# A change to a kernel

A Trainium2 kernel in raw Bass. Each change is traced through the code before it is run; then its result is given, and at the end why.

## The inputs

From the reference program:

~~~python
D_MODEL = 1024
BATCH = 1
SEQ = 512
DEPTH = 2
N_MIXERS = 2
MIX_WIDTH = D_MODEL
X_WIDTH = D_MODEL // 4
N_X_HEADS = 4
X_HEAD_DIM = X_WIDTH // N_X_HEADS
SEQ_MIX_WIDTH = MIX_WIDTH - X_WIDTH
LIN_HEAD_DIM = 128
N_LIN_HEADS = SEQ_MIX_WIDTH // LIN_HEAD_DIM
CONV_WIDTH = 4
CHUNK = 64
SB_HEAD_DIM = 64
N_SB_HEADS = SEQ_MIX_WIDTH // SB_HEAD_DIM
SB_BLOCK = 128
N_MEM = 256
D_FF = 4 * D_MODEL
EPS = 1e-6
N_A_LAYERS = (DEPTH + 1) // 2
N_B_LAYERS = DEPTH // 2
IN_A = 4 * SEQ_MIX_WIDTH + 2 * N_LIN_HEADS + X_WIDTH
IN_B = 3 * SEQ_MIX_WIDTH + X_WIDTH
DEPTH_2 = 1
MEM_LEN = 256
POOL_WIDTH = D_MODEL // 2
POOL_WINDOWS = (2, 4, 8, 16)
POOL_GROUPS = len(POOL_WINDOWS)
POOL_GROUP_WIDTH = POOL_WIDTH // POOL_GROUPS
DIFF_HEADS = 4
DIFF_HEAD_DIM = 64
DIFF_V_DIM = 2 * DIFF_HEAD_DIM
Q_WIDTH = DIFF_HEADS * 2 * DIFF_HEAD_DIM
ATTN_WIDTH = DIFF_HEADS * DIFF_V_DIM
MIX_WIDTH_2 = POOL_WIDTH + ATTN_WIDTH
Q_BLOCK = 128
ROPE_THETA = 10000.0
CROSS_HEADS = 4
NORM_EPS = 1e-6
def setup_inputs(seed=0):
    out = dict(first_inputs(seed))
    for name, value in second_inputs(seed + 1).items():
        if name != "x":
            out[name + "_2"] = value
    return out
def setup_inputs(seed=0):
    import zlib
    import numpy as np
    out = dict(_drawn_inputs(seed))
    spreads = {}
    factors = {'mem_norm': 3.485,
     'dt_bias_a': 8.0,
     'g_mix_2': 8.0,
     'pool_scale_2': 8.0,
     'lambda_q1_2': 8.0,
     'lambda_k1_2': 8.0,
     'lambda_q2_2': 4.113,
     'lambda_k2_2': 8.0,
     'g_subln_2': 34.511,
     'g_cross_2': 8.0,
     'g_mem_2': 8.0,
     'g_mlp_2': 16.411,
     'g_final_2': 8.03}
    for name, (base, spread) in spreads.items():
        noise = np.random.default_rng([zlib.crc32(name.encode()), seed]).standard_normal(out[name].shape)
        drawn = base * np.exp(spread * noise) if base else spread * noise
        out[name] = jnp.asarray(drawn.astype(out[name].dtype))
    for name, factor in factors.items():
        out[name] = (out[name] * factor).astype(out[name].dtype)
    return out
~~~

## The kernel

This version passes the check below. Parts that the changes do not touch are left out, as marked.

~~~python
import numpy as np
import concourse.bass as bass
from concourse import mybir
from contextlib import ExitStack
F32 = mybir.dt.float32
F32R = mybir.dt.float32r
ALU = mybir.AluOpType
ACT = mybir.ActivationFunctionType
AX = mybir.AxisListType
P = 128
S = 512
D = 1024
# ... lines 13 to 37 left out
R0 = {name: u - KEY_UNITS * (u > KEYS) for name, u in U0.items()}
# ... lines 39 to 63 left out
SB_ALL = 1280
# ... lines 65 to 70 left out
emptied_act emptied_dve eps first0 first1 first2 first3 gate_silu gated gc_mm hh hi hi0 hl kb kq_mm kr_mm kv_t kv_tr l2sq
# ... lines 72 to 74 left out
df_b rows_in rows_tr rq rs rsc rv sb_z sb_half sb_keep sb_beta sb_first sb_scan sb_w sb_t sb_at sb_o
# ... lines 76 to 80 left out
def program(nc, ws, xt_in, memt_in, memt2_in, par_in, con_in, rope_in, rcnt_in, out):
    ctx = ExitStack()
    with ctx:
        def sb(name, shape, dt=F32, scope=ctx, align=32):
            return scope.enter_context(nc.sbuf_tensor(name, shape, dt, align_bytes=align))
        sems = {}
# ... lines 87 to 133 left out
        PS = ctx.enter_context(nc.psum_tensor("PS", [P, 8, 512], F32))
        PSF = PS[:, :, :].rearrange("p b n -> p (b n)")
# ... lines 136 to 177 left out
        with ExitStack() as sc:
# ... lines 179 to 183 left out
            KEEP0 = sb("KEEP0", [P, SB_ALL + 4], scope=sc)
            ABUF = sb("ABUF", [P, SB_ALL], scope=sc)
# ... lines 186 to 201 left out
        YF = Y[:, :, :].rearrange("p k n -> p (k n)")
# ... lines 203 to 209 left out
        KEEP = [KEEP0[:, 0:SB_ALL + 1], YF[:, SB_ALL:2 * SB_ALL + 1]]
        BETA = [YF[:, 0:SB_ALL], YF[:, 2 * SB_ALL + 4:3 * SB_ALL + 4]]
        AWT = ABUF
        FIRST = SQ[:, :, :].rearrange("p k n -> p (k n)")[:, 0:513]
        DP0 = [YF[:, 0:SB_ALL], HIGH_END[:, 0:SB_ALL]]
        DP1 = LOW_END[:, 0:SB_ALL]
        HEAD_SQ = [t[:, SB_ALL:SB_ALL + S] for t in (YF, HIGH_END, LOW_END)] + [SQ[:, 3, :]]
# ... lines 217 to 253 left out
        def blk(ap, b, n=P):
            return ap[:, b * n:(b + 1) * n]
        def blocks(ap):
            return ap.rearrange("p (b n) -> p b n", b=NB)
        def lin(base, step, i):
            return base if i is None else i * step + base
        def bc_blocks(ap):
            return ap.unsqueeze(1).to_broadcast([P, NB, P])
        def per_block(ap):
            return ap.unsqueeze(2).to_broadcast([P, NB, P])
        def segments(name):
            u, n = R0[name], NU[name]
            head = n if n <= 6 or name.endswith("mlp") else 2 + n % 2
            out_ = [(u + r, None) for r in range(head)]
            if head < n:
                out_.append((u + head, (n - head) // 2))
            return out_
        def run_phase(eng, name, fn):
            for u, pairs in segments(name):
                if pairs is None:
                    fn(u, None, 0)
                else:
                    with eng.Fori(0, pairs) as i:
                        fn(u, i, 2)
                        fn(u + 1, i, 2)
        def emptied(kind, u, j, i=None, step=0):
            return lin(EMPTIED[kind][u] + j + 1, 2 * step, i)
        def early_bank(u, t):
            return PS[:, 7 * t if u == 0 else u, (0 if u == 0 else t * UC):(UC if u == 0 else (t + 1) * UC)]
        SQ_BASE = {name: 8 * n for n, name in enumerate(SUMS)}
        ADDS = [6 if name in ("A.post", "A.post2", "B.post", "B.post2", "final") else 7 for name in SUMS]
        ADD_BASE = [sum(ADDS[:n]) for n in range(len(SUMS) + 1)]
        NORMS = [n for n in SUMS if n != "mem"]
        def score_at(c, b):
            return DF_OFF[b] + (0 if c == 0 else 256 if b == 1 else 1536)
        def sums_done(n):
            return SUMS.index(n) + 1
        def bcast_done(n):
            return NORMS.index(n) + 1
        def copies_done(n):
            return sum(1 for x in NORMS[:bcast_done(n)] if x not in POSTS)
        def split_done(q, k):
            return 8 * SPLITS.index(q) + k + 1
        def added(m):
            return ADD_BASE[m // 8] + max(m % 8, 1)
        def mlp_tiles(L):
            return (UPH, UPL, HH, HL) if L == 2 else (HH, HL, UPH, UPL)
        def head_bank(h):
            return 4 * (h % 2) + (2 if h < 2 else 0)
        POSTS = ["A.post", "A.post2", "B.post", "B.post2"]
        KEY_FIRST, KEY_EARLY = 2, 3
        PAIRED = ("A.mlp", "B.qk", "B.mlp", "C.u")
        VIDX = {"C.v": 0}
        MEM_BANKS = ((4, 7), (3, 7))
        GATE_PLACES = {"scores": 0, "turn": 8, "weigh": 12, "every": 5}
        VALUE_PLACES = {"scores": 1, "turn": 16, "weigh": 24, "every": 10}
        STICK_PLACES = (62,)
# ... lines 311 to 317 stand in the diff
            wide, narrow = SB_ROWS[c][0][1], SB_ROWS[c][1][1]
            return (0, wide)[x] if h == 0 else (wide + 2 * narrow, wide + narrow)[x]
        def sb_at(c, h, t, j):
            return row_at(c, h, 0 if t == SB_ROWS[c][0][0] else 1) + j * P
        block = ctx.enter_context(nc.Block())
        @block.sync
        def _(sp):
            for k in range(0, KD, 2):
                sp.dma_start(STG[0][:, k:k + 2, :].rearrange("p k n -> p (k n)"),
                             ws[0, :, k * UC:(k + 2) * UC]).then_inc(sems[f"first{k // 2}"], 16)
            sp.dma_start(STG[1][:, :, :].rearrange("p k n -> p (k n)"), ws[1]).then_inc(sems["load1"], 16)
            sp.dma_start(XT[:, 0:4, :], xt_in[:, 0:4, :]).then_inc(sems["x_in0"], 16)
            sp.wait_ge(sems["lo"], 1)
            sp.dma_start(STG[0][:, :, :].rearrange("p k n -> p (k n)"), ws[2]).then_inc(sems["load0"], 16)
            sp.dma_start(CON[:, :], con_in).then_inc(sems["const_in"], 16)
            sp.wait_ge(sems["lo"], 2)
            sp.dma_start(STG[1][:, :, :].rearrange("p k n -> p (k n)"), ws[3]).then_inc(sems["load1"], 16)
            sp.dma_start(XT[:, 4:8, :], xt_in[:, 4:8, :]).then_inc(sems["x_in1"], 16)
            sp.dma_start(PAR[:, P:NPAR], par_in[:, P:NPAR]).then_inc(sems["par_in"], 16)
            for first, end, skip in ((2, KEYS // 2, 0), (KEYS // 2, RING // 2, KEY_UNITS)):
                with sp.Fori(first, end) as i:
                    for j in range(2):
                        sp.wait_ge(sems["lo"], lin(j - 1, 2, i))
                        sp.dma_start(STG[j][:, :, :].rearrange("p k n -> p (k n)"),
                                     ws[bass.ds(i * 2 + (j + skip), 1)].rearrange("a p n -> p (a n)"))\
                            .then_inc(sems[f"load{j}"], 16)
            for k in range(KD):
                sp.wait_ge(sems["out_ready"], k + 1)
                sp.dma_start(out[k * P:(k + 1) * P, :], Y[:, k, :]).then_inc(sems["out_dma"], 16)
            sp.wait_ge(sems["out_dma"], 16 * KD)
        @block.gpsimd
        def _(pool):
            pool.memset(EPST[:, :], EPS).then_inc(sems["eps"], 1)
            pool.memset(ONE1[:, :], 1.0).then_inc(sems["eps"], 1)
            for e in range(2):
                pool.memset(CONV_IN[e][:, 0:3], 0.0).then_inc(sems["cb_zero"], 1)
            def sum_squares(name, n=S):
                base = SQ_BASE[name]
                a0 = ADD_BASE[SUMS.index(name)]
                for k in range(1, ADDS[SUMS.index(name)] + 1):
                    pool.wait_ge(sems["sq"], base + k + 1)
                    if k == 1:
                        if a0:
                            pool.wait_ge(sems["ss"], SUMS.index(name))
                        pool.tensor_tensor(SQA[:, 0:n], SQ[:, base % 4, 0:n], SQ[:, (base + 1) % 4, 0:n],
                                           ALU.add).then_inc(sems["sqa"], 1)
                    else:
                        pool.wait_ge(sems["sqa"], a0 + k - 1)
                        pool.tensor_tensor(SQA[:, 0:n], SQA[:, 0:n], SQ[:, (base + k) % 4, 0:n],
                                           ALU.add).then_inc(sems["sqa"], 1)
            def split_lo(u):
                place = PAIRED.index([name for name in PAIRED if R0[name] + 1 == u][0])
                pool.wait_ge(sems["hi0"], KD // 2 + 1 + place)
                pool.wait_ge(sems["lo"], u)
                pool.tensor_tensor(WL[u % 2][:, 0:4, :], STG[u % 2][:, 0:4, :], WH[u % 2][:, 0:4, :].bitcast(F32), ALU.subtract)
                pool.wait_ge(sems["hi"], u + 1)
                pool.tensor_tensor(WL[u % 2][:, 4:8, :], STG[u % 2][:, 4:8, :], WH[u % 2][:, 4:8, :].bitcast(F32), ALU.subtract)\
# ... lines 375 to 446 left out
            for t in range(8):
                pool.wait_ge(sems["emptied_dve"], emptied("dve", R0["C.qk"] + t // 2, t % 2))
# ... lines 449 to 466 left out
        def _(pe):
            I_ = con("ident")
# ... lines 469 to 491 left out
            def spread_tokens(name, nt=NB):
                pe.wait_ge(sems["rsc"], sums_done(name))
                for b in range(nt):
                    last = pe.transpose(PS[:, 4, b * P:(b + 1) * P], RSC[:, b:b + 1].to_broadcast([P, P]), I_)
                last.then_inc(sems["bc"], 1)
            def wait_bank(u, j, i=None, step=0):
                if u >= 2:
                    kind = KIND[u - 2]
                    pe.wait_ge(sems[f"emptied_{kind}"], emptied(kind, u - 2, j, i, step))
            def product(u, i, step, xh, xl, split=None, between=None, tiles=2, ready="hl", halfway=None, beside=None,
# ... lines 502 to 510 left out
                if split is not None:
                    wait_bank(u, 0, i, step)
                    wait_bank(u, 1, i, step)
                    for n, k in enumerate(order):
# ... lines 515 to 627 left out
            def value_rows(u, beside):
                s, r = u % 2, u - R0["B.v"]
                pe.wait_ge(sems["lo"], u + 1)
                for t in range(NB):
                    p = 2 * r + t // 2
                    if t % 2 == 0 and p == 0:
                        pe.wait_ge(sems["emptied_dve"], emptied("dve", R0["B.qk"] + 5, 0))
                    elif t % 2 == 0 and p < 3:
                        pe.wait_ge(sems["emptied_dve"], emptied("dve", R0["B.memq"], p - 1))
                    elif t % 2 == 0 and p < 5:
                        pe.wait_ge(sems["emptied_act"], emptied("act", R0["B.v"] + (p - 3) // 2, (p - 3) % 2))
# ... lines 639 to 649 left out
            def memory_beside(a, q, k, v, places, ready):
# ... lines 651 to 660 left out
                def turn(i):
# ... lines 662 to 666 left out
                    for b in range(2):
                        for m in range(MB):
                            last = pe.transpose(PS[:, tbank, m * MEM + b * P:m * MEM + (b + 1) * P],
                                                HALF[i % 2][:, b * MEM + m * P:b * MEM + (m + 1) * P], I_)
# ... lines 671 to 689 left out
            def cross_attention(q, k, v):
                chunks = 2
                def scores(h):
                    e = h % 2
                    if h != 1:
                        pe.wait_ge(sems["emptied_dve"], emptied("dve", R0["C.cq"] + (2 if h == 0 else 3), 1))
                    if h >= 2:
                        pe.wait_ge(sems["ma_exp"], 4 * (8 + h - 1))
                    for b in range(NB):
                        for c in range(chunks):
                            last = mm(PSF[:, (4 * e) * 512 + b * MEM:(4 * e) * 512 + (b + 1) * MEM], blk(q(h, c), b), k(h, c),
                                      c == 0, c == chunks - 1)
                    last.then_inc(sems["ma_s"], 1)
                def turn(h):
                    e = h % 2
                    pe.wait_ge(sems["ma_p"], 16 + h + 1)
                    for b in range(NB):
                        for m in range(MB):
                            last = pe.transpose(PS[:, head_bank(h) + m, b * P:(b + 1) * P],
                                                PROB[e][:, b * MEM + m * P:b * MEM + (m + 1) * P], I_)
# ... lines 710 to 726 left out
            def turn_values(name):
                def fn(r):
                    for j in range(2):
                        t = 2 * r + j
                        vi = VIDX[name] + t
                        pe.wait_ge(sems["emptied_dve"], emptied("dve", R0[name] + r, j))
                        if vi >= 2:
                            pe.wait_ge(sems["vrow"], vi - 1)
                        for b in range(NB):
                            last = pe.transpose(PS[:, 5 + t % 2, b * P:(b + 1) * P], blk(Y[:, t % 2, :], b), I_)
# ... lines 737 to 786 left out
            def delta_net():
# ... lines 788 to 793 left out
                def key_rows(n, bank):
                    for b in range(NB):
                        last = pe.transpose(PS[:, bank, b * P:(b + 1) * P], blk(head(6, n), b), I_)
                    last.then_inc(sems["kr_mm"], 1)
                def value_rows_of(n, bank):
                    for b in range(NB):
                        last = pe.transpose(PS[:, bank, b * P:(b + 1) * P], blk(head(12, n), b), I_)
# ... lines 801 to 960 left out
                pe.wait_ge(sems["emptied_dve"], emptied("dve", R0["A.gate"] + 2, 1))
# ... lines 962 to 973 left out
                pe.wait_ge(sems["osq"], 3 * g + 6)
                for e in range(3):
                    for b in range(NB):
                        last = mm(PS[:, bank, NB * e + b:NB * e + b + 64], blk(KDC[e], b), con("ones")[:, 0:64], True, True)
                last.then_inc(sems["oss"], 1)
            def norm_rows(n, bank):
                pe.wait_ge(sems["ors"], n // 3 + 1)
                for b in range(NB):
                    c = NB * (n % 3) + b
                    last = pe.transpose(PS[:, bank, b * P:(b + 1) * P], NRM[:, 1, c:c + 1].to_broadcast([P, P]), I_)
                last.then_inc(sems["ob_mm"], 1)
            def norms_beside(n):
                if n == 0:
                    pe.wait_ge(sems["t1"], 3)
                    norm_sums(1, 4)
                if n == 1:
                    norm_rows(3, 3)
                    norm_rows(4, 4)
                if n == 2:
                    pe.wait_ge(sems["gated"], 1)
                    norm_rows(5, 5)
            def out_beside_norms(u, order):
                def step_k(v, j, n):
                    k, bank = order[n], PS[:, 2 * (v % 2) + j, :]
                    wh, wl = WH[v % 2][:, k, j * P:(j + 1) * P], WL[v % 2][:, k, j * P:(j + 1) * P]
                    mm(bank, wh, HH[:, k, :], n == 0, False)
                    mm(bank, wh, HL[:, k, :], False, False)
                    last = mm(bank, wl, HH[:, k, :], False, n == KD - 1)
                    if n == KD - 1:
                        last.then_inc(sems["tile"], 1)
                pe.wait_ge(sems["lo"], u + 2)
                for n in range(KD):
                    pe.wait_ge(sems["hl"], split_done("A.mix", n))
                    step_k(u, 0, n)
                    step_k(u, 1, n)
                    step_k(u + 1, 0, n)
                    norms_beside(n)
                for n in range(KD):
                    step_k(u + 1, 1, n)
                for v in range(u + 2, u + NU["A.out"]):
                    product(v, None, 0, HH, HL)
            def stick_scores(n):
                g, c = n // 2, n % 2
                if n:
                    pe.wait_ge(sems["sb_beta"], n)
                for h, bank in ((0, 1), (1, 2), (0, 0), (1, 1)):
                    if (h, bank) == (1, 1):
                        pe.wait_ge(sems["sb_half"], n + 1)
                    hs = slice(64 * h, 64 * h + 64)
                    for x, (t, w) in enumerate(SB_ROWS[c]):
                        o = row_at(c, h, x)
                        a, b = max(o, 512 * bank), min(o + w, 512 * bank + 512)
                        if a < b:
                            last = mm(PSF[:, SB_SCORES + a:SB_SCORES + b], QB[hs, g, t * P:(t + 1) * P], KB[hs, g, a - o:b - o],
                                      True, True, skip_group_check=True)
                    if (h, bank) == (0, 1):
                        last.then_inc(sems["sb_half"], 1)
# ... lines 1031 to 1047 stand in the diff
                        pe.wait_ge(sems["hl"], split_done("B.mix", g))
                    for i, (t, j) in enumerate(SB_BLOCKS[c]):
                        for h in range(2):
                            o = sb_at(c, h, t, j)
                            last = mm(PS[64 * h:64 * h + 64, SB_OUT[g % 2], t * P:(t + 1) * P], VB[:, g, j, 64 * h:64 * h + 64],
                                      AWT[:, o:o + P], i == 0 and c == 0, j == t, skip_group_check=True)
                    last.then_inc(sems["sb_o"], 1)
                for n in range(12):
                    if n + 1 < 12:
                        stick_scores(n + 1)
                    if n:
                        apply(n - 1)
                    turn(n)
                apply(11)
            def layer_c_mixer():
                def scores(h):
                    if h:
                        pe.wait_ge(sems["df_exp"], 8 * h)
                    for c, b in ((0, 1), (1, 3), (0, 3), (1, 2), (0, 2), (1, 0), (0, 0), (1, 1)):
                        if b == 1 and c:
                            pe.wait_ge(sems["df_b"], h + 1)
                        last = mm(PSF[:, score_at(c, b):score_at(c, b) + DF_WID[b]], QC[64 * c:64 * c + 64, h, b * P:(b + 1) * P],
                                  KC[64 * c:64 * c + 64, h, 0:DF_WID[b]], True, True)
                        if b == 1:
                            last.then_inc(sems["df_s" if c else "df_b"], 1)
                def pooled(g):
                    pe.wait_ge(sems["pool_z"], g + 1)
                    if g >= 2:
                        pe.wait_ge(sems["mixed"], g - 1)
                    mm(PS[:, 6 + g % 2, :], par("w_pool", g * P, P), UT[:, g, 16:16 + S], True, True).then_inc(sems["pool_mm"], 1)
                def memory_part(r, t):
                    u = R0["C.mem"] + r
                    s, c = u % 2, slice(t * P, (t + 1) * P)
                    out = PS[:, 5, t * UC:(t + 1) * UC]
                    if t == 0:
                        pe.wait_ge(sems["lo"], u + 1)
                        if r:
                            pe.wait_ge(sems["emptied_act"], emptied("act", u - 1, 1))
                    for k in range(KD):
                        if r == t == 0:
                            pe.wait_ge(sems["hl"], split_done("mem2", k))
                        mm(out, MH2[:, k, c], WH[s][:, k, :], k == 0, False)
                        mm(out, ML2[:, k, c], WH[s][:, k, :], False, False)
                        last = mm(out, MH2[:, k, c], WL[s][:, k, :], False, k == KD - 1)
                    last.then_inc(sems["tile"], 1)
                def turn(h, r):
                    n = 3 * h + r
                    if n:
                        pe.wait_ge(sems["df_at"], n)
                    for j in ((0,), (1, 3), (2,))[r]:
                        for b in range(j, NB):
                            o = SB_OFF[j] + (b - j) * P - 512 * r
                            last = pe.transpose(PS[:, 7, o:o + P], DP0[h % 2][:, DF_OFF[b] + j * P:DF_OFF[b] + (j + 1) * P], I_)
                    last.then_inc(sems["df_tr"], 1)
                def apply(h, r):
                    pe.wait_ge(sems["df_at"], 3 * h + r + 1)
                    if h and r == 0:
# ... lines 1105 to 1110 left out
                def last_gates(u):
                    pe.wait_ge(sems["lo"], u + 1)
                    for j in range(2):
# ... lines 1114 to 1120 left out
                        if j == 0:
                            pe.wait_ge(sems["rope_done"], 8)
                            pe.wait_ge(sems["emptied_dve"], emptied("dve", u - 1, 1))
# ... lines 1124 to 1139 left out
                for h in range(3):
                    pe.wait_ge(sems["df_a"], 4 * h + 4)
                    if h == 0:
                        pe.wait_ge(sems["emptied_dve"], emptied("dve", ug + 3, 1))
# ... lines 1144 to 1154 left out
            def out_between_heads(u, apply):
                def turn_last(r):
                    for j in ((0,), (1, 3), (2,))[r]:
                        for b in range(j, NB):
                            o = SB_OFF[j] + (b - j) * P - 512 * r
                            last = pe.transpose(PS[:, (7, 2, 3)[r], o:o + P],
                                                DP0[1][:, DF_OFF[b] + j * P:DF_OFF[b] + (j + 1) * P], I_)
# ... lines 1162 to 1178 left out
                def head_factors(h):
                    for b in range(NB):
                        last = pe.transpose(PS[:, HEAD_FACTORS[h], b * P:(b + 1) * P],
                                            COEF[:, NB * h + b:NB * h + b + 1].to_broadcast([P, P]), I_)
                    last.then_inc(sems["df_bc"], 1)
                pe.wait_ge(sems["emptied_act"], emptied("act", R0["C.mem"] + 3, 1))
# ... lines 1185 to 1211 left out
            def turn_keys(L):
                pe.wait_ge(sems["emptied_act"], emptied("act", R0["AB"[L] + ".mem"], 1))
                for f in range(2):
                    for t in range(MB):
                        last = pe.transpose(PS[:, 5 + L, f * MEM + t * P:f * MEM + (t + 1) * P], KR[L][:, t, f * P:(f + 1) * P], I_)
# ... lines 1217 to 1229 left out
            def beside_gate(n):
# ... lines 1231 to 1238 left out
                if n == 0:
                    pe.wait_ge(sems["emptied_dve"], emptied("dve", R0["A.bg"], 1))
                    for b in range(NB):
                        last = pe.transpose(PS[:, 5, b * 12:(b + 1) * 12], blk(BGT[0:12, :], b), I_[0:12, 0:12])
# ... lines 1243 to 1246 left out
                if n == 4:
# ... lines 1248 to 1250 left out
                    for ty in range(3):
                        last = pe.transpose(PS[0:64, 5, P + ty * P:2 * P + ty * P], ROWS_IN[:, ty, :], I_)
                    last.then_inc(sems["rows_tr"], 1)
            memory_a = memory_beside(0, lambda h: MQ[(h % 2) * 64:(h % 2) * 64 + 64, h // 2, :],
                                     lambda h: KT_MEM[0][(h % 2) * 64:(h % 2) * 64 + 64, h // 2, :],
                                     lambda h, m: V_MEM[0][:, m, h * 64:h * 64 + 64], GATE_PLACES,
                                     lambda: pe.wait_ge(sems["emptied_dve"], emptied("dve", R0["A.memq"], 1)))
# ... lines 1258 to 1268 left out
            memory_b = memory_beside(1, lambda h: MQB[(h % 2) * 64:(h % 2) * 64 + 64, h // 2, :],
                                     lambda h: KT_MEM[1][(h % 2) * 64:(h % 2) * 64 + 64, h // 2, :],
                                     lambda h, m: V_MEM[1][:, m, h * 64:h * 64 + 64], VALUE_PLACES,
                                     lambda: pe.wait_ge(sems["emptied_dve"], emptied("dve", R0["B.memq"], 1)))
# ... lines 1273 to 1298 left out
        def _(act):
            def A(o, i, f, **kw):
                return act.activation(o, i, f, **kw)
# ... lines 1302 to 1335 left out
            def units(name, norm=None, evac=None, behind=None, post=None):
                def fn(u, i, step):
                    first = u == R0[name] and i is None
                    if post and u == R0[name] + NU[name] - 1:
# ... lines 1340 to 1346 left out
                        A(Y[:, KD - 1, :], bank, ACT.Copy).then_inc(sems["emptied_act"], 1)
# ... lines 1348 to 1363 left out
            def memory_unit(u, dst, norm=None):
# ... lines 1365 to 1368 left out
                for t in range(MB):
                    act.wait_ge(sems["tile"], 2 * u + t + 1)
                    A(dst(t), PS[:, 2 * (u % 2) + t, 0:UC], ACT.Copy, scale=RSC[:, t:t + 1]).then_inc(sems["emptied_act"], 1)
                if not norm:
                    split_hi(u + 2)
            def mlp(L):
# ... lines 1375 to 1378 left out
                def up(u, i, step, t, j, q):
                    act.wait_ge(sems["emptied_dve"], emptied("dve", u, j, i, step))
# ... lines 1381 to 1400 left out
                for r in range(4):
# ... lines 1402 to 1406 left out
                    for k in (2 * r, 2 * r + 1):
                        act.wait_ge(sems["emptied_dve"], emptied("dve", ub + 28 + r, k % 2))
# ... lines 1409 to 1430 left out
            def out_tile(name, sums):
                def evac(u, i, step, j):
# ... lines 1433 to 1436 left out
                    A(Y[:, k, :], bank, ACT.Copy).then_inc(sems["emptied_act"], 1)
# ... lines 1438 to 1466 left out
            def cross_attention(scale):
                def soft(h):
# ... lines 1469 to 1472 left out
                    for b in range(NB):
                        A(PROB[e][:, b * MEM:(b + 1) * MEM], PSF[:, 2048 * e + b * MEM:2048 * e + (b + 1) * MEM], ACT.Exp,
                          scale=scale, bias=MST[:, e, 1, b:b + 1], accum_out=MST[:, e, 2, b:b + 1]).then_inc(sems["ma_exp"], 1)
                def turned(h):
# ... lines 1477 to 1480 left out
                    A(PROBT[e], PSF[:, head_bank(h) * 512:head_bank(h) * 512 + 1024], ACT.Copy).then_inc(sems["ma_pt"], 1)
# ... lines 1482 to 1499 left out
            def delta_net():
# ... lines 1501 to 1531 left out
                def solved(g):
                    for e in range(3):
                        n = 3 * g + e
                        act.wait_ge(sems["u_mm"], 2 * n + 1)
                        A(QKV[:, 12 + n, :], PS[:, e, :], ACT.Copy).then_inc(sems["u_sb"], 1)
                def outputs():
                    for e in range(3):
                        act.wait_ge(sems["o_mm"], e + 1)
                        A(QKV[:, e, :], PS[:, 5 + e, :], ACT.Copy).then_inc(sems["osq"], 1)
                def squares(g):
                    for e in range(3):
                        act.wait_ge(sems["o_mm" if g else "osq"], 3 * g + e + 1)
                        A(KDC[e], PS[:, 5 + e, :] if g else QKV[:, e, :], ACT.Square).then_inc(sems["osq"], 1)
                def roots(g):
                    act.wait_ge(sems["ow"], g + 1)
                    A(NRM[:, 0, :], NRM[:, 0, :], ACT.Sqrt, scale=1.0 / P).then_inc(sems["ort"], 1)
                decay(0)
                split_hi(R0["A.out"] + 1)
                act.wait_ge(sems["sc_dve"], 8)
                A(RQK[:, 6:12, :].rearrange("p t b -> p (t b)"), SMALL[:, 6, :], ACT.Sqrt).then_inc(sems["late_in"], 1)
                for lv in range(1, 6):
                    for e in range(3):
                        copies(0, lv, e)
                    if 3 <= lv <= 4:
                        values(lv - 3)
                    for t in ((), (), (0, 1), (2,), (3,), (4, 5))[lv]:
                        gate(t)
                last_level(0)
                values(2)
                act.preload_act_table_set("natural_log_exp_and_others")
                solved(0)
                outputs()
                decay(1)
                squares(0)
                A(WARM[:, :], EPST[:, :], ACT.Sqrt)
                for lv in range(1, 6):
                    for e in range(3):
                        copies(1, lv, e)
                    if lv == 3:
                        roots(0)
                    if lv >= 4:
                        values(lv - 1)
                last_level(1)
                values(5)
                solved(1)
                act.wait_ge(sems["u_mm"], 12)
                act.wait_ge(sems["ma_out"], 4)
                for n, k in enumerate((6, 7, 0, 1, 2)):
                    if n >= 2:
                        act.wait_ge(sems["gated0"], n - 1)
                    mix_hi("A.mix", k, QKV[:, k, :] if k < NT else CX[:, k - NT, :])
                squares(1)
                roots(1)
                for k in (3, 4, 5):
                    act.wait_ge(sems["gated"], k - 2)
                    mix_hi("A.mix", k, QKV[:, k, :])
            def stick_parts(n):
# ... lines 1589 to 1605 stand in the diff
                        stick_parts(n + 1)
                    stick_turned(n)
                    if n == 2:
                        for k in (6, 7):
                            mix_hi("B.mix", k, MO[:, k - NT, :])
                    if n % 2 == 0 and n >= 2:
                        pair_out(n // 2 - 1)
                    if n == 10:
                        split_hi(R0["B.out"] + 1)
                pair_out(NT - 1)
            def pair_out(g):
                act.wait_ge(sems["sb_o"], 2 * g + 2)
                A(HH[:, g, :], PS[:, SB_OUT[g % 2], :], ACT.Copy).then_inc(sems["hh"], 1)
            def values(name, dst):
                def fn(r):
                    for j in range(2):
                        t = 2 * r + j
                        act.wait_ge(sems["vtr"], VIDX[name] + t + 1)
                        A(dst[:, t, :, :].rearrange("p b n -> p (b n)"), PS[:, 5 + t % 2, :], ACT.Copy).then_inc(sems["vrow"], 1)
                return fn
            def value_units(name, dst):
                turned = values(name, dst)
                for r in range(NU[name]):
                    if r:
                        turned(r - 1)
                    split_hi(R0[name] + r + 2)
                turned(NU[name] - 1)
            act.dma_start(PAR[:, 0:P], par_in[:, 0:P]).then_inc(sems["gains_in"], 16)
            for k in range(0, KD, 2):
                act.dma_start(MX[:, k:k + 2, :], memt_in[:, k:k + 2, :]).then_inc(sems[f"mem_in{k // 2}"], 16)
            act.wait_ge(sems["eps"], 2)
            A(WARM[:, :], EPST[:, :], ACT.Sqrt)
            act.wait_ge(sems["gains_in"], 16)
            for k in range(0, KD, 2):
                act.wait_ge(sems[f"first{k // 2}"], 16)
                A(WH[0][:, k:k + 2, :], STG[0][:, k:k + 2, :], ACT.Copy).then_inc(sems["hi"] if k == KD - 2 else sems["hi0"], 1)
                act.wait_ge(sems[f"mem_in{k // 2}"], 16)
                for kk in (k, k + 1):
                    A(MH[:, kk, :], MX[:, kk, :], ACT.Copy, scale=par("mem_norm", kk)).then_inc(sems["hh"], 1)
            split_hi_half(1, 0)
            split_hi_half(1, 1)
            def memory_squares(k0, k1):
                for k in range(k0, k1):
                    square("mem", k, MX[:, k, :], MEM)
            def stream_hi(k0, k1):
                act.wait_ge(sems[f"x_in{k0 // 4}"], 16)
                for k in range(k0, k1):
                    A(HH[:, k, :], XT[:, k, :], ACT.Copy, scale=par("pre_mix0", k)).then_inc(sems["hh"], 1)
            um = R0["A.mem"]
            def memory_tiles(u, dst):
                for t in range(MB):
                    act.wait_ge(sems["tile"], 2 * u + 2)
                    A(dst[:, t, :], early_bank(u, t), ACT.Copy,
                      scale=RSC[:, t:t + 1]).then_inc(sems["emptied_act"], 1)
            memory_squares(0, 4)
            split_hi(um + 2)
# ... lines 1662 to 1685 left out
            def conv_tile(u, i, step, j):
                t = 2 * (u - R0["A.qkv"]) + j
                act.wait_ge(sems["emptied_dve"], emptied("dve", u, j, i, step))
# ... lines 1689 to 1760 left out
            act.wait_ge(sems["emptied_dve"], emptied("dve", R0["A.gate"] + 2, 1))
# ... lines 1762 to 1773 left out
            def value_tiles(r, j):
# ... lines 1775 to 1780 left out
                last.then_inc(sems["emptied_act"], 1)
# ... lines 1782 to 1812 left out
            def gate_sig(u, i, step, j):
                k = 2 * (u - R0["C.gate"]) + j
                act.wait_ge(sems["emptied_dve"], emptied("dve", u, j))
# ... lines 1816 to 1833 left out
            def exponentials(h, c):
# ... lines 1835 to 1840 left out
                for b in range(NB):
                    o, n = DF_OFF[b], DF_WID[b]
                    A((DP1 if c else DP0[h % 2])[:, o:o + n], PSF[:, score_at(c, b):score_at(c, b) + n], ACT.Exp, scale=64 ** -0.5,
                      bias=DMX[:, c, 1, b:b + 1], accum_out=DST[:, c, NB * h + b:NB * h + b + 1]).then_inc(sems["df_exp"], 1)
            def turned_weights(h, r):
# ... lines 1846 to 1848 left out
                n = SB_ALL - 1024 if r == 2 else 512
                A(DAT[:, 512 * r:512 * r + n], PS[:, (7, 2, 3)[r] if h == 3 else 7, 0:n], ACT.Copy).then_inc(sems["df_at"], 1)
            def memory_values(r):
                act.wait_ge(sems["tile"], 2 * (R0["C.mem"] + r) + 2)
                act.wait_ge(sems["rsc"], sums_done("mem2"))
                for t in range(MB):
                    A(CV[:, t, UC * r:UC * (r + 1)], PS[:, 5, t * UC:(t + 1) * UC], ACT.Copy, scale=RSC[:, t:t + 1])\
                        .then_inc(sems["emptied_act"], 1)
# ... lines 1857 to 1901 left out
            for r in range(NU["C.out"]):
                if r < 3:
                    split_hi(R0["C.out"] + r + 2)
                operand("C.cross", "C.cross", XT, "g_cross",
                        lambda k: act.wait_ge(sems["emptied_dve"], emptied("dve", R0["C.out"] + k // 2, k % 2)),
# ... lines 1907 to 1911 left out
            def stream_tile(u, i, step, j):
                k = 2 * (u - R0["C.co"]) + j
                operand("C.mlp", "C.mlp", XT, "g_mlp", lambda k: act.wait_ge(sems["emptied_dve"], emptied("dve", u, j)),
# ... lines 1915 to 1918 left out
        def _(dve):
            def stt(o, a, s_, b, op0, op1):
                return dve.scalar_tensor_tensor(out=o, in0=a, scalar=s_, in1=b, op0=op0, op1=op1)
            def tt(o, a, b, op):
                return dve.tensor_tensor(o, a, b, op)
# ... lines 1924 to 1966 left out
            def mlp(L):
# ... lines 1968 to 1971 left out
                def up(u, i, step, t, j):
# ... lines 1973 to 1976 left out
                    dve.wait_ge(sems["emptied_dve"], emptied("dve", u, j, i, step))
# ... lines 1978 to 2027 left out
            def post_and_operand(post, gain, q, gain_in):
# ... lines 2029 to 2031 left out
                def scaled(k):
                    if k in (0, KD - 1) and post in ("A.post", "B.post"):
                        dve.wait_ge(sems["emptied_act"], emptied("act", R0[post[0] + ".out"] + 3, k // (KD - 1)))
# ... lines 2035 to 2065 left out
            def cross_attention(scale):
                def top(h):
# ... lines 2068 to 2070 left out
                    dve.tensor_reduce(MST[:, e, 0, :], PSF[:, 2048 * e:2048 * e + 1024].rearrange("p (b m) -> p b m", b=NB),
# ... lines 2072 to 2094 left out
            def delta_net():
# ... lines 2096 to 2194 left out
                            continue
                        for e in range(3):
                            dve.wait_ge(sems["sc_k"], i + 3 + e + 1)
                            if b == 0:
                                dve.tensor_copy(STATE[:, e, :], PS[:, e, P:2 * P]).then_inc(sems["st"], 1)
                            else:
                                stt(STATE[:, e, :], STATE[:, e, :], SC[:, 3 * g + e, 7, b:b + 1], PS[:, e, P:2 * P], ALU.mult,
                                    ALU.add).then_inc(sems["st"], 1)
                        if g and b == 1:
                            gated(2, 4)
                prepare(0)
                level(0, 1)
                queries(0, 6)
                queries(1, 7)
                dve.wait_ge(sems["late_in"], 3)
                sc(tt(SC[:, :, 2, :], SC[:, :, 1, :], RQK[:, 6:12, :], ALU.mult))
                level(0, 2)
                queries(2, 6)
                level(0, 3)
                keys(0, 6)
                level(0, 4)
                keys(1, 7)
                last_level(0)
                keys(2, 6)
                split_lo(R0["A.out"] + 1)
                solved(0)
                dve.wait_ge(sems["gate_silu"], NT)
                recur(0)
                prepare(1)
                level(1, 1)
                queries(3, 6)
                queries(4, 7)
                level(1, 2)
                queries(5, 6)
                norm_sums(0, 7)
                level(1, 3)
                norm_roots(0)
                keys(3, 6)
                level(1, 4)
                keys(4, 7)
                last_level(1)
                keys(5, 7)
                solved(1)
                recur(1)
                for q, k in enumerate((0, 1, 2)):
                    mix_lo("A.mix", 2 + q, QKV[:, k, :], k)
                norm_sums(1, 4)
                norm_roots(1)
                for n in (3, 4, 5):
                    gated(n, n, PS[:, 5 + n - 3, :])
            def stick_first():
                dve.memset(FIRST, 0.0).then_inc(sems["sb_first"], 1)
                dve.memset(KEEP[0][:, SB_ALL:SB_ALL + 1], 0.0).then_inc(sems["sb_first"], 1)
                dve.wait_ge(sems["sb_first"], 1)
                dve.tensor_copy(FIRST[:, 384:512], con("ident")).then_inc(sems["sb_first"], 1)
            def stick_breaking():
# ... lines 2251 to 2258 stand in the diff
                                .then_inc(sems["sb_scan"], 1)
# ... lines 2260 to 2267 stand in the diff
                dve.wait_ge(sems["sb_first"], 4)
                for n in range(12):
                    g = n // 2
                    scan(n)
                    if n == 3:
                        for q, k in enumerate((6, 7)):
                            mix_lo("B.mix", q, MO[:, k - NT, :], k)
                    if n % 2 == 1 and n >= 3:
                        mix_lo("B.mix", g + 1, PS[:, SB_OUT[(g - 1) % 2], :], g - 1)
                    weights(n)
                split_lo(R0["B.out"] + 1)
                mix_lo("B.mix", NT + 1, PS[:, SB_OUT[(NT - 1) % 2], :], NT - 1)
            def vstage(name):
                def evac(u, i, step, j):
                    t = 2 * (u - R0[name]) + j
                    if t >= 2:
                        dve.wait_ge(sems["vtr"], VIDX[name] + t - 1)
                    tt(Y[:, t % 2, :], PS[:, 2 * (u % 2) + j, :], RS[:, :], ALU.mult).then_inc(sems["emptied_dve"], 1)
                return evac
            dve.wait_ge(sems["gains_in"], 16)
            for k in range(0, KD, 2):
                if k == KD - 2:
                    dve.wait_ge(sems["hi"], 1)
                else:
                    dve.wait_ge(sems["hi0"], k // 2 + 1)
                ks = slice(k, k + 2)
                tt(WL[0][:, ks, :], STG[0][:, ks, :], WH[0][:, ks, :].bitcast(F32), ALU.subtract)\
                    .then_inc(sems["lo"] if k == KD - 2 else sems["lo0"], 1)
                operand_lo("mem", MX, "mem_norm", MH, ML, MEM, k, k + 2)
            for half in range(2):
                ks = slice(4 * half, 4 * half + 4)
                if half:
                    dve.wait_ge(sems["hi"], 2)
                else:
                    dve.wait_ge(sems["hi0"], KD // 2)
                tt(WL[1][:, ks, :], STG[1][:, ks, :], WH[1][:, ks, :].bitcast(F32), ALU.subtract)\
                    .then_inc(sems["lo" if half else "lo0"], 1)
            split_lo(2)
            operand_lo("A.in", XT, "pre_mix0", k1=4)
            split_lo(3)
            operand_lo("A.in", XT, "pre_mix0", k0=4)
            invert("mem", MB)
            split_lo(4)
            split_lo(5)
            dve.wait_ge(sems["const_in"], 16)
            dve.wait_ge(sems["par_in"], 16)
            dve.wait_ge(sems["cb_zero"], 2)
            def conv_tile(u, i, step, j):
                r = u - R0["A.qkv"]
                if r:
                    dve.wait_ge(sems["conv"], lin(6 * r - 1 + j, 6 * step, i))
                tt(CONV_IN[j][:, 3:3 + S], PS[:, 2 * (u % 2) + j, :], RS[:, :], ALU.mult).then_inc(sems["emptied_dve"], 1)
                if j:
                    for tap in range(1, 4):
                        for jj in range(2):
                            tj = 2 * (u - R0["A.qkv"]) + jj
# ... lines 2324 to 2411 left out
            for q, k in enumerate((3, 4, 5)):
# ... lines 2413 to 2445 left out
            def pool_windows(g):
                before = 2 + sum(gg + 2 for gg in range(g))
                src = UT[:, g, :]
                if g == 0:
                    dve.wait_ge(sems["rcnt_in"], 16)
                    dve.wait_ge(sems["lam"], 2)
                    dve.wait_ge(sems["emptied_dve"], emptied("dve", R0["C.u"] + 1, 1))
# ... lines 2453 to 2486 left out
            def top(h, c):
                dve.wait_ge(sems["df_s"], h + 1)
                if c:
                    first = PSF[:, 1920:2048].unsqueeze(1)
                    two = PSF[:, 2304:2560].rearrange("p (a n) -> p a n", a=2)
                else:
                    first = PSF[:, 384:1536].rearrange("p (a n) -> p a n", n=384)[:, :, 0:P]
                    two = PSF[:, 896:1920].rearrange("p (a n) -> p a n", a=2)[:, :, 0:P]
# ... lines 2495 to 2498 left out
                for cc, b in ((1, 0), (1, 2), (1, 3)) if c else ((0, 0), (0, 1), (0, 2), (0, 3), (1, 1)):
                    last = dve.tensor_reduce(DMX[:, cc, 0, b:b + 1], PSF[:, score_at(cc, b):score_at(cc, b) + DF_WID[b]], AX.X, ALU.max)
# ... lines 2501 to 2708 left out
~~~

## The check

Each version is built for the chip and then run in the instruction-level simulator with its race detector on. The run must end, and the outputs must be finite and agree with the reference within bounds. A version can fail by a data race, a semaphore race, a deadlock, NaN or inf, wrong values, a read of memory that it has not written, or a refusal by the build. The simulator fills memory that was never written with NaN and refuses most reads of bytes that still belong to an earlier tile.

## Change 1, to the kernel above

~~~diff
--- before.py
+++ after.py
@@ -311,7 +311,7 @@
         def value_bank(p):
             return (2, 0, 1, 2, 0, 3)[p]
         SB_BLOCKS = (((3, 0), (3, 1), (3, 2), (3, 3), (0, 0)), ((2, 0), (2, 1), (1, 0), (2, 2), (1, 1)))
-        SB_SCORES, SB_TURNED = 2048, 0
+        SB_SCORES, SB_TURNED, HEAD = 2048, 0, SB_ALL // 2
         SB_OUT = (7, 3)
         SB_ROWS = (((3, 512), (0, 128)), ((2, 384), (1, 256)))
         def row_at(c, h, x):
@@ -1031,17 +1031,18 @@
                 last.then_inc(sems["sb_z"], 1)
             def stick_breaking():
                 def turn(n):
-                    pe.wait_ge(sems["sb_w"], n + 1)
-                    if n:
-                        pe.wait_ge(sems["sb_at"], n)
-                    else:
-                        pe.wait_ge(sems["emptied_act"], emptied("act", R0["B.v"] + 2, 0))
-                    for o in range(0, SB_ALL, P):
-                        last = pe.transpose(PSF[:, SB_TURNED + o:SB_TURNED + o + P], BETA[n % 2][:, o:o + P], I_)
-                    last.then_inc(sems["sb_t"], 1)
+                    for h in range(2):
+                        pe.wait_ge(sems["sb_w"], 2 * n + h + 1)
+                        if n:
+                            pe.wait_ge(sems["sb_at"], 2 * n - 1 + h)
+                        else:
+                            pe.wait_ge(sems["emptied_act"], emptied("act", R0["B.v"] + 2, 0))
+                        for o in range(HEAD * h, HEAD * h + HEAD, P):
+                            last = pe.transpose(PSF[:, SB_TURNED + o:SB_TURNED + o + P], BETA[n % 2][:, o:o + P], I_)
+                        last.then_inc(sems["sb_t"], 1)
                 def apply(n):
                     g, c = n // 2, n % 2
-                    pe.wait_ge(sems["sb_at"], n + 1)
+                    pe.wait_ge(sems["sb_at"], 2 * n + 2)
                     if n == 2:
                         pe.wait_ge(sems["emptied_act"], emptied("act", R0["B.v"] + 2, 1))
                     if c == 0 and g >= 2:
@@ -1589,17 +1590,19 @@
                 e = n % 2
                 act.wait_ge(sems["sb_z"], n + 1)
                 if n >= 2:
-                    act.wait_ge(sems["sb_w"], n - 1)
+                    act.wait_ge(sems["sb_w"], 2 * n - 2)
                 z = PSF[:, SB_SCORES:SB_SCORES + SB_ALL]
                 A(KEEP[e][:, 0:SB_ALL], z, ACT.Sigmoid, scale=-1.0).then_inc(sems["sb_keep"], 1)
                 if n >= 2:
-                    act.wait_ge(sems["sb_t"], n - 1)
+                    act.wait_ge(sems["sb_t"], 2 * n - 2)
                 A(BETA[e], z, ACT.Sigmoid).then_inc(sems["sb_beta"], 1)
             def stick_turned(n):
-                act.wait_ge(sems["sb_t"], n + 1)
-                if n:
-                    act.wait_ge(sems["sb_o"], n)
-                A(AWT[:, :], PSF[:, SB_TURNED:SB_TURNED + SB_ALL], ACT.Copy).then_inc(sems["sb_at"], 1)
+                for h in range(2):
+                    o = HEAD * h
+                    act.wait_ge(sems["sb_t"], 2 * n + h + 1)
+                    if n:
+                        act.wait_ge(sems["sb_o"], n)
+                    A(AWT[:, o:o + HEAD], PSF[:, SB_TURNED + o:SB_TURNED + o + HEAD], ACT.Copy).then_inc(sems["sb_at"], 1)
             def stick_breaking():
                 for n in range(12):
                     if n + 1 < 12:
@@ -2251,8 +2254,8 @@
                 def scan(n):
                     e, c = n % 2, n % 2
                     dve.wait_ge(sems["sb_keep"], n + 1)
-                    for x, (t, w) in enumerate(SB_ROWS[c]):
-                        for h in range(2):
+                    for h in range(2):
+                        for x, (t, w) in enumerate(SB_ROWS[c]):
                             o = row_at(c, h, x)
                             keep = KEEP[e][:, o + 1:o + w + 1][:, ::-1]
                             dve.tensor_tensor_scan(keep, keep, FIRST[:, 513 - w:513][:, ::-1], 0.0, ALU.mult, ALU.max)\
@@ -2260,8 +2263,11 @@
                 def weights(n):
                     e = n % 2
                     dve.wait_ge(sems["sb_beta"], n + 1)
-                    dve.wait_ge(sems["sb_scan"], 4 * n + 4)
-                    tt(BETA[e], BETA[e], KEEP[e][:, 1:SB_ALL + 1], ALU.mult).then_inc(sems["sb_w"], 1)
+                    for h in range(2):
+                        o = HEAD * h
+                        dve.wait_ge(sems["sb_scan"], 4 * n + 2 * h + 2)
+                        tt(BETA[e][:, o:o + HEAD], BETA[e][:, o:o + HEAD], KEEP[e][:, o + 1:o + HEAD + 1], ALU.mult)\
+                            .then_inc(sems["sb_w"], 1)
                 split_lo(R0["B.out"])
                 dve.wait_ge(sems["ma_tr"], 16)
                 dve.memset(KEEP[1][:, SB_ALL:SB_ALL + 1], 0.0).then_inc(sems["sb_first"], 1)
~~~

### Trace

**Step 1. Hunks in order.**
- Constants: adds `HEAD = SB_ALL // 2` = 640, next to `SB_SCORES` 2048 and `SB_TURNED` 0.
- PE `turn(n)`: two passes over h of five transposes from `BETA[n % 2]` into `PSF[0:1280]` (banks 0 to 2). It waits `sb_w` 2n+h+1 and `sb_at` 2n-1+h, and increments `sb_t` twice.
- PE `apply(n)`: waits `sb_at` 2n+2.
- ACT `stick_parts(n)`: waits `sb_w` 2n-2 and `sb_t` 2n-2.
- ACT `stick_turned(n)`: two copies of 640 columns from PSUM to `AWT`, two increments of `sb_at`.
- DVE `scan`: h is now the outer loop, x the inner.
- DVE `weights`: two multiplies of 640 columns, waits `sb_scan` 4n+2h+2, two increments of `sb_w`.

**Step 2. Does 640 split the heads?** `row_at` gives head 0 offsets 0 and `wide`, and head 1 offsets `wide + 2 * narrow` and `wide + narrow`. For c=0 (512, 128), head 0 covers 0..511 and 512..639; head 1 covers 640..767 and 768..1279. For c=1 (384, 256), head 0 covers 0..383 and 384..639; head 1 covers 640..895 and 896..1279. Both split at 640, and 640 is five blocks of P, so `range(HEAD * h, HEAD * h + HEAD, P)` yields 0..512 and 640..1152.

**Step 3. Scan counts and the shifted operand.** Four scans run per n. With h outer, the first two belong to head 0, so `sb_scan` 4n+2 means head 0 is scanned, and 4n+4 both. At n=0 the waits are 2 and 4; at n=11, 46 and 48. Head 0 reads `KEEP[e][:, 1:641]`. Column 640 looks like head 1's, but the scan slice is `o + 1:o + w + 1`: with c=0, o=512, w=128 it is 513..640, and with c=1, o=384, w=256 it is 385..640. Head 0's scans therefore write column 640, and head 1's start at 641. The slices are disjoint, so the new scan order leaves the values unchanged. Head 1 ends by reading column 1280, the zeroed column, as before.

**Step 4. `sb_w`.** Two increments per n, both from DVE. PE at n=0 waits 1 then 2; at n=5, 11 then 12; at n=11, 23 then 24. ACT in `stick_parts(n)` waits 2n-2, the total after `weights(n-2)`, before overwriting `KEEP[e]`: for n=2 that is 2, for n=11 it is 20. The buffer is free of its readers by then.

**Step 5. `sb_t` and BETA.** `stick_parts(n)` waits `sb_t` 2n-2, both transposed halves of n-2, before rewriting `BETA[e]`. While PE transposes BETA's head 0, DVE writes BETA's head 1 columns 640..1279; those bytes are disjoint in SBUF, and head 1's transposes wait for `sb_w` 2n+2. The data is ordered.

**Step 6. `AWT`.** ACT waits `sb_o` ≥ n before each copy for n ≥ 1, so `apply(n-1)` has finished reading. `apply(n)` waits 2n+2, both copies: 2 at n=0, 24 at n=11. The copies read PSUM and write SBUF, legal for ScalarE.

**Step 7. Can PE refill banks 0..2 while ACT still copies head 1 of n-1?** `turn(n)` with h=0 waits only `sb_at` 2n-1, which is head 0 of n-1. At n=1 that is 1, while head 1's copy reads 640..1279, bank 1 included, and PE would write 512..639 in bank 1. The loop calls `apply(n - 1)` before `turn(n)`, and `apply(n - 1)` waits `sb_at` 2n. PE's stream holds there, so all copies of n-1 are complete before any transpose of n. That line closes this direction; the weaker wait is harmless.

**Step 8. Can PE write head 1 of n while ACT copies head 0 of the same n?** A bank holds 512 fp32 columns. Head 0 occupies 0..511 in bank 0 and 512..639 in bank 1. Head 1 occupies 640..1023 in bank 1 and 1024..1279 in bank 2. Bank 1 is shared by the two halves.

At n=0, PE issues five transposes for head 0, and the last raises `sb_t` to 1. ACT's `act.wait_ge(sems["sb_t"], 1)` passes, and it reads `PSF[0:640]`, on all 128 partitions. PE for h=1 waits `sb_w` 2 (DVE) and repeats the `emptied_act` wait already met. Its first transpose writes `PSF[640:768]`, bank 1, all partitions. Nothing names ACT's head 0 copy, whose increment is `sb_at` 1.

At n=5, PE for h=1 waits `sb_w` 12 and `sb_at` 10. The value 10 is the end of n=4; head 0's copy of n=5 raises it to 11. At n=11 the wait is 22 while the copy in question gives 23. Every trip is the same. ACT's `sb_o` wait of n is already met by `apply(n-1)`, earlier on PE, so it separates nothing.

**Step 9. Does another path order them?** DVE's head 1 multiply waits `sb_scan` 4n+4 and nothing from `stick_turned(n)`. ACT executes `stick_parts(n+1)` before `stick_turned(n)`, which only moves the copy's time. The old code raised `sb_t` once, after all ten transposes, and waited for the whole copy, so PE and ACT were never together in these banks. The split removed that. Timing does not help: the multiply of 640 fp32 columns and ACT's 640-column copy each take well over half a microsecond, so overlap is plausible.

**Step 10. Is this a fault though the bytes are disjoint?** The Trainium skill's PSUM page says two different engines on one bank and one 32-partition quadrant at once raise a collision even at disjoint columns, and that guards must be by bank and quadrant, not address. Both accesses cover all four quadrants of bank 1. The kernel itself guards that way: `memory_tiles` waits `2 * u + 2` before either half when both share a bank.

**Step 11. Remaining places.** Deadlock: `turn(n)` needs `weights(n)`, which needs scan and beta of n from `stick_parts(n)`, which needs n-2 only; `stick_turned(n)` needs `turn(n)` and `apply(n-1)`. No cycle appears. Each semaphore has one incrementing engine in order. Other users of `sb_w`, `sb_t` or `sb_at` may stand in left-out lines and are not guessed at.

**Step 12. Weighing.** Counts, offsets and values agree; no hang or stale read is visible. The one fault is bank 1: PE's head 1 transposes against ACT's head 0 copy, unordered from n=0 on. The forecast is a data race by PSUM bank conflict.

Verdict before the run: it fails with a data race (chance of passing: 6 in 100).

### Result

The version failed with a data race.

~~~text
PsumBankConflict: PSUM bank conflict (core 0): Activation READ(PS) and the earlier PE WRITE(PS) both use PSUM bank 1, partitions 0-31, and nothing orders them: the earlier instruction is PE instruction #4444 and engine Activation is only synchronized with PE instructions through #4441.
Prior Instruction I-4768 :  PE Matmult out=[dt.float32@PS_set+896:[[4096, 128], [1, 128]]] in=[dt.float32@CON_set:[[2048, 128], [1, 128]], dt.float32@Y_set+896:[[4096, 128], [1, 128]]] start_tensor_calc=True stop_tensor_calc=True is_transpose=True tile_size=(128, 128) tile_position=(0, 0) 
Current Instruction I-10175 : ACT Activation wait:S[sb_t]>=1 out=[dt.float32@ABUF_set:[[1280, 128], [1, 640]]] in=[dt.float32@PS_set:[[4096, 128], [1, 640]], 0, 1, 0] func=ActivationFunctionType.Copy  update:S[sb_at]++1
~~~

## Trying a fix

Step 8 already found this fault. PE write `PS+896` (#4444) is head 1's third transpose, in bank 1; ACT's copy of columns 0..639, waiting for `sb_t` 1, covers PE only through #4441. Head 1's transposes must wait for `sb_at` 2n+1, at n=0 too.

~~~diff
--- before.py
+++ after.py
@@ -1034,6 +1034,6 @@
                     for h in range(2):
                         pe.wait_ge(sems["sb_w"], 2 * n + h + 1)
-                        if n:
-                            pe.wait_ge(sems["sb_at"], 2 * n - 1 + h)
+                        if n or h:
+                            pe.wait_ge(sems["sb_at"], 2 * n + h)
                         else:
                             pe.wait_ge(sems["emptied_act"], emptied("act", R0["B.v"] + 2, 0))
~~~

Head 1's transposes now follow head 0's copy of the same n: counts 1 at n=0, 23 at n=11. Head 0 waits 2n, already met by `apply(n - 1)`. That copy needs only `sb_t` 2n+1 and `sb_o` n, both raised earlier on PE, so no cycle appears. Splits by head in scan, multiply, transpose and copy remain. The remaining risk is a left-out user of the doubled semaphores, or a fault hidden behind this one. Chance of passing: 88 in 100.

The patched version passed the check.

The pass confirms that waiting for `sb_at` 2n+1 orders head 1's bank 1 transposes after head 0's copy; the patched version was not run on a chip. This cures the fault. "Head 1's transposes must wait" is too wide: those at 1024 and 1152 write bank 2, which that copy never reads, so their possible overlap with it is given up. "That copy needs only" is false too: for n < 11 the copy also stands behind `stick_parts(n + 1)` on ScalarE, which waits for `sb_z` n+2 and, for n ≥ 1, for `sb_w` 2n and `sb_t` 2n. In the printed lines `stick_scores(n + 1)`, `weights(n - 1)` and `turn(n - 1)` raise these, and none of them needs head 1's transposes of n, so no cycle appears.

## Why change 1 failed

The deciding rule is in the Trainium skill's PSUM page: two engines may not touch one bank and quadrant at once, even at disjoint columns. Before the change, `turn(n)` signalled once, after all ten transposes, and its next transposes waited for the one copy of all 1280 columns.

A chip would be harmed if the accesses overlap in time: the page records `PSUM_COLLISION` and mostly wrong data for a colliding read. This version's overlap on a chip is not run.

The trace in hindsight. The forecast before the first run was right. Step 8 decided it, by setting head 1's wait for `sb_at` 2n against the copy that gives 2n+1; step 10 supplied the bank rule. One clause of step 11 is false: `stick_parts(n)` does not need n-2 only, since it waits for `sb_z` n+1, and for n ≥ 1 `stick_scores(n)` waits for `sb_beta` n, which `stick_parts(n-1)` raises; this order adds no cycle, and the verdict did not rest on it. Step 8 named the first transpose, `PSF[640:768]`; the message names the third, in the same unordered set. The patched version keeps the split at column 640 and the doubled counts, so its pass agrees with steps 2 to 6, though no run tested one of them alone. It does not test step 7's claim that head 0's wait for `sb_at` 2n-1 is harmless, because the patch raises that wait to 2n; the claim rests on the printed wait in `apply(n - 1)`. It also shows no failure from the users of the semaphores in unprinted lines that step 11 left open. Step 9's durations are estimates.

To carry over. When one transfer through PSUM is split so that one engine may access the second part while another accesses the first, divide both parts' column ranges by 512 fp32. Where a bank holds some of each on the same 32-partition quadrant, order those accesses with a semaphore, even where the bytes are disjoint.
